# A change to a kernel

A Trainium2 kernel in raw Bass. Each change is traced through the code before it is run; then its result is given, and at the end why.

## The inputs

From the reference program:

~~~python
D_MODEL = 1024
BATCH = 1
SEQ = 2048
DEPTH = 2
DEC_BATCH = 1
DEC_SEQ = 256
PAST_LEN = 128
N_MIXERS = 2
N_ATTN_LAYERS = (DEPTH + 1) // 2
N_FNET_LAYERS = DEPTH // 2
DA_HEADS = 8
DA_HEAD_DIM = D_MODEL // DA_HEADS // 2
DA_V_DIM = 2 * DA_HEAD_DIM
FN_GROUPS = 8
FN_GROUP_DIM = D_MODEL // FN_GROUPS
Q_BLOCK = 128
EPS = 1e-6
SUBLN_EPS = 1e-5
LAMBDA_STD = 0.1
kernel_name = "diffattn_fnet_interleaved_encoder"
_drawn_inputs = setup_inputs
def setup_inputs(seed: int = 0) -> dict:
    key = jax.random.key(seed)
    ks = jax.random.split(key, 16)
    D = D_MODEL
    na, nf = N_ATTN_LAYERS, N_FNET_LAYERS
    nrm = jax.random.normal
    return {
        "x_prompt": nrm(ks[0], (BATCH, SEQ, D), jnp.float32),
        "x_sample": nrm(ks[1], (DEC_BATCH, DEC_SEQ, D), jnp.float32),
        "attn_norm": 1.0 + 0.01 * nrm(ks[2], (na, D), jnp.float32),
        "attn_w_in": nrm(ks[3], (na, D, 4 * D), jnp.float32) * D ** -0.5,
        "attn_lambda_q1": LAMBDA_STD * nrm(ks[4], (na, DA_HEAD_DIM), jnp.float32),
        "attn_lambda_k1": LAMBDA_STD * nrm(ks[5], (na, DA_HEAD_DIM), jnp.float32),
        "attn_lambda_q2": LAMBDA_STD * nrm(ks[6], (na, DA_HEAD_DIM), jnp.float32),
        "attn_lambda_k2": LAMBDA_STD * nrm(ks[7], (na, DA_HEAD_DIM), jnp.float32),
        "attn_subln": 1.0 + 0.01 * nrm(ks[8], (na, DA_V_DIM), jnp.float32),
        "attn_w_out": nrm(ks[9], (na, D, D), jnp.float32) * D ** -0.5,
        "fnet_norm": 1.0 + 0.01 * nrm(ks[10], (nf, D), jnp.float32),
        "fnet_w_in": nrm(ks[11], (nf, D, 2 * D), jnp.float32) * D ** -0.5,
        "fnet_w_out": nrm(ks[12], (nf, D, D), jnp.float32) * D ** -0.5,
        "final_norm": 1.0 + 0.01 * nrm(ks[13], (D,), jnp.float32),
    }
def setup_inputs(seed=0):
    import zlib
    import numpy as np
    out = dict(_drawn_inputs(seed))
    spreads = {}
    factors = {'attn_norm': 5.878,
     'attn_lambda_k1': 3.78,
     'attn_lambda_q2': 3.988,
     'attn_subln': 8.0,
     'fnet_norm': 8.0,
     'final_norm': 5.483}
    for name, (base, spread) in spreads.items():
        noise = np.random.default_rng([zlib.crc32(name.encode()), seed]).standard_normal(out[name].shape)
        drawn = base * np.exp(spread * noise) if base else spread * noise
        out[name] = __import__('jax').numpy.asarray(drawn.astype(out[name].dtype))
    for name, factor in factors.items():
        out[name] = (out[name] * factor).astype(out[name].dtype)
    return out
~~~

## The kernel

This version passes the check below. Parts that the changes do not touch are left out, as marked.

~~~python
import math
from contextlib import ExitStack
import numpy as np
import concourse.bass as bass
from concourse import mybir
F32 = mybir.dt.float32
F32R = mybir.dt.float32r
ALU = mybir.AluOpType
ACT = mybir.ActivationFunctionType
AX_X = mybir.AxisListType.X
P = 128
D = 1024
KB = D // P
S_PROMPT, S_SAMPLE = 2048, 256
T = S_PROMPT + S_SAMPLE
HEADS = 8
HD = 64
GROUP = 512
# ... lines 19 to 32 left out
def f32(ap):
    return ap.bitcast(F32)
class Memory:
# ... lines 36 to 40 left out
    def sb(self, name, shape, dt=F32):
        return self.stack.enter_context(self.nc.sbuf_tensor(f"{self.tag}_{name}", shape, dt))
    def ps(self, name, shape, dt=F32):
        return self.stack.enter_context(self.nc.psum_tensor(f"{self.tag}_{name}", shape, dt))
    def sem(self, name):
        self.sems.append(self.nc.alloc_semaphore(f"{self.tag}_{name}"))
        return self.sems[-1]
# ... lines 48 to 63 left out
def three_pass(pe, out, a_hi, a_lo, b_hi, b_lo, ks, first=True, last=True):
    mm = None
    for n, k in enumerate(ks):
        pe.matmul(out, a_hi(k), b_hi(k), start=first and n == 0, stop=False)
        pe.matmul(out, a_hi(k), b_lo(k), start=False, stop=False)
        mm = pe.matmul(out, a_lo(k), b_hi(k), start=False, stop=last and n == len(ks) - 1)
    return mm
def project_resident(nc, tag, w_dram, norm_dram, ident_dram, sections, source, copies):
    with ExitStack() as stack:
# ... lines 73 to 106 left out
        out_lo = m.sem("out_lo")
# ... lines 108 to 116 left out
        def units(eng):
# ... lines 118 to 132 left out
        with nc.Block() as block:
# ... lines 134 to 183 left out
            def _(pe):
# ... lines 185 to 188 left out
                with pe.Fori(0, NT // 2) as j:
                    for s in range(2):
# ... lines 191 to 193 left out
                        for k in range(KB):
                            mm = pe.transpose(acc[:, 2 * s + k // 4, (k % 4) * P:(k % 4 + 1) * P],
# ... lines 196 to 285 left out
def attend_prompt(nc, qk_hi, qk_lo, v_dram, o_dram, consts, lam_vectors, copies):
    S, NB = S_PROMPT, S_PROMPT // P
    PAIR = 2 * P
    NP = NB // 2
    NC = NB // 4
    HALF = 2 * GROUP
    UNITS = 4 * NB + NC
    RING = 3
    with ExitStack() as stack:
# ... lines 295 to 316 left out
        consts_in = m.sem("consts_in")
# ... lines 318 to 350 left out
        SKIPPED = 2 * NC
# ... lines 352 to 372 left out
        with nc.Block() as block:
            @block.sync
            def _(sp):
# ... lines 376 to 380 left out
                def row(src, h, at, rows, t0, n):
# ... lines 382 to 386 left out
                def load_q(h, g):
                    s, t0 = g % 2, g * PAIR
                    for n in range(2):
# ... lines 390 to 393 left out
                        sp.dma_start(f32(qb[HD:, s, n]), row(consts["penalty"], h, 0, ALIBI, t0, PAIR)).then_inc(q_in[s], 16)
                    sp.dma_start(f32(diag[:, s]), row(consts["diag"], h, 0, P, 0, P)).then_inc(q_in[s], 16)
                def load_v(h):
                    sp.dma_start(vt[:], row(v_dram, h, 0, P, 0, S)).then_inc(v_in, 16)
# ... lines 398 to 404 left out
                def step(h, hs, q):
# ... lines 406 to 413 left out
                    if parts["out"]:
# ... lines 415 to 418 left out
                        sp.dma_start(row(o_dram, prev, 0, P, t0, PAIR), o_out[:, s]).then_inc(o_stored[s], 16)
# ... lines 420 to 431 left out
            def _(pe):
                pe.wait_ge(consts_in, 96)
                def score_half(h, hs, q, j):
# ... lines 435 to 444 left out
                    for c in range(2):
# ... lines 446 to 451 left out
                        mm = pe.matmul(out[:, c], qb[:, s, n, at:at + P], kb[:, hs, n, cols],
                                       start=False, stop=True)
                    mm.then_inc(scores, 1)
                def turn_weights(h, q, c):
# ... lines 456 to 459 left out
                    for x in range(4):
                        k = 4 * c + x
                        mm = pe.transpose(turned[:, x * P:(x + 1) * P], p0[:, (q - 2) % 4, k * P:(k + 1) * P], ident[:])
                    mm.then_inc(turns, 1)
                def turn_v(h, q, c):
# ... lines 465 to 467 left out
                    for x in range(4):
                        k = 4 * c + x
                        mm = pe.transpose(turned[:, x * P:(x + 1) * P], vt[:, k * P:(k + 1) * P], ident[:])
                    mm.then_inc(turns, 1)
                def pair_product(h, q, part):
# ... lines 473 to 475 left out
                    if k0 == 0:
                        last = unit(h, 3, "v", NC - 1) if q == 4 else unit(h, q - 1, "w", NC - 1) if q else UNITS * h - SKIPPED - 1
                        pe.wait_ge(turned_out, last + 1)
                        wait(pe, o_copied, g)
                    for k in range(k0, k0 + 2):
                        mm = pe.matmul(o_acc[:], vv[:, k], wt[:, s, k], start=k == 0, stop=k == NB - 1)
                    if k0 == NB - 2:
                        mm.then_inc(pair_done, 1)
# ... lines 484 to 513 left out
            def _(act):
                lambda_exps(act, lam)
                def take_weights(h, q, c):
                    act.wait_ge(turns, unit(h, q, "w", c) + 1)
                    s, at = ((q - 2) // 2) % 2, (q % 2) * P
                    act.activation(wt[:, s, 4 * c:4 * c + 4, at:at + P], turned[:].rearrange("p (k t) -> p k t", k=4),
                                   ACT.Copy).then_inc(turned_out, 1)
                def take_v(h, q, c):
                    act.wait_ge(turns, unit(h, q, "v", c) + 1)
                    act.activation(vv[:, 4 * c:4 * c + 4], turned[:].rearrange("p (k t) -> p k t", k=4),
                                   ACT.Copy).then_inc(turned_out, 1)
                def exponential(h, q, j):
# ... lines 526 to 528 left out
                    if j == 0 and not (isinstance(h, int) and h == 0 and q < 4):
                        last = unit(h, q - 2, "w", NC - 1) if q >= 2 else unit(h, NB - 2 + q, "w", NC - 1) - UNITS
                        act.wait_ge(turns, last + 1)
# ... lines 532 to 538 left out
                def step(h, hs, q):
# ... lines 540 to 549 left out
                    if parts["out"]:
# ... lines 551 to 554 left out
                        act.activation(o_out[:, s], o_acc[:], ACT.Copy).then_inc(o_copied, 1)
# ... lines 556 to 621 left out
def attend_sample(nc, qk_hi, qk_lo, v_dram, o_dram, consts, lam_vectors):
    S, NB, T0 = S_SAMPLE, S_SAMPLE // P, S_PROMPT
    with ExitStack() as stack:
# ... lines 625 to 648 left out
        consts_in = m.sem("consts_in")
# ... lines 650 to 667 left out
        with nc.Block() as block:
            @block.sync
            def _(sp):
                sp.dma_start(ident[:], consts["ident"]).then_inc(consts_in, 16)
                sp.dma_start(f32(ident_r[:]), consts["ident"]).then_inc(consts_in, 16)
                for s in range(2):
                    for n in range(2):
                        sp.dma_start(f32(kb[HD:, s, n]), consts["position"][:, 0:S]).then_inc(consts_in, 16)
# ... lines 676 to 679 left out
                for h in range(HEADS):
# ... lines 681 to 683 left out
                    for n in range(2):
                        rows = slice(HD * n, HD * n + HD)
                        for dst, src, head in ((ka[0:HD, s, n], qk_hi, HEADS + h), (ka[HD:, s, n], qk_hi, HEADS + h),
                                               (kb[0:HD, s, n], qk_lo, HEADS + h), (qa[0:HD, s, n], qk_hi, h),
                                               (qa[HD:, s, n], qk_lo, h), (qb[0:HD, s, n], qk_hi, h)):
                            sp.dma_start(f32(dst), src[head, rows, T0:T]).then_inc(head_in[s], 16)
                        sp.dma_start(f32(qb[HD:, s, n]), consts["penalty"][h, :, 0:S]).then_inc(head_in[s], 16)
                    sp.dma_start(f32(diag[:, s]), consts["diag"][h]).then_inc(head_in[s], 16)
# ... lines 692 to 699 left out
            def _(pe):
                pe.wait_ge(consts_in, 96)
                for h in range(HEADS + 1):
                    s = h % 2
                    if h < HEADS:
                        pe.wait_ge(head_in[s], 256 * (h // 2 + 1))
                        wait(pe, exps, 4 * (h - 1))
                        for n in range(2):
                            for q in range(NB):
# ... lines 709 to 712 left out
                                mm = pe.matmul(out, qb[:, s, n, at], kb[:, s, n], start=False, stop=True)
                        mm.then_inc(scores, 1)
                        wait(pe, v_lo, h)
                        for k in range(NB):
                            mm = pe.transpose(turned_v[:, k * P:(k + 1) * P], vt[:, s, k * P:(k + 1) * P], ident[:])
                        mm.then_inc(v_turned, 1)
                    if h >= 1:
# ... lines 720 to 722 left out
                        for k in range(NB):
                            for q in range(NB):
                                mm = pe.transpose(turned_w[:, (NB * k + q) * P:(NB * k + q + 1) * P],
                                                  p0[:, s, q, k * P:(k + 1) * P], ident[:])
                        mm.then_inc(w_turned, 1)
# ... lines 728 to 733 left out
            def _(act):
                lambda_exps(act, lam)
                for h in range(HEADS + 1):
                    s = h % 2
                    if h < HEADS:
                        act.wait_ge(v_turned, h + 1)
                        wait(act, o_done, h - 1)
                        act.activation(vh[:, s].rearrange("p k t -> p (k t)"), turned_v[:], ACT.Copy).then_inc(v_hi, 1)
# ... lines 742 to 749 left out
                    if h >= 1:
                        g, s = h - 1, (h - 1) % 2
                        act.wait_ge(w_turned, g + 1)
                        act.activation(wth[:, s].rearrange("p k t -> p (k t)"), turned_w[:], ACT.Copy).then_inc(w_hi, 1)
                        act.wait_ge(o_done, g + 1)
                        wait(act, o_stored[s], 16 * (g // 2))
                        act.activation(o_out[:, s], o_acc[:], ACT.Copy).then_inc(o_copied, 1)
# ... lines 757 to 795 left out
def project_rows(nc, tag, w_dram, branch, gate, residual, out, ident_dram=None, subln=None, columns=None, column_norm=None, final_norm=None):
    HALF_H = KB // 2
    N_UNITS = 2 * N_PAIRS
    SLOTS = 4
    rms = subln is not None
    with ExitStack() as stack:
# ... lines 802 to 831 left out
        consts_in = m.sem("consts_in")
# ... lines 833 to 851 left out
        def part(buffer, n):
            u = n % 2
            return buffer[:, (n // 2) % 2, HALF_H * u:HALF_H * u + HALF_H]
        with nc.Block() as block:
            @block.sync
            def _(sp):
# ... lines 858 to 886 left out
                if rms:
                    sp.dma_start(row_w[:], subln).then_inc(consts_in, 16)
# ... lines 889 to 891 left out
                if rms:
                    sp.dma_start(ident[:], ident_dram).then_inc(consts_in, 16)
                    sp.dma_start(norm_w[:], column_norm).then_inc(consts_in, 16)
                if final_norm is not None:
                    sp.dma_start(fn[:], final_norm.to_broadcast([P, D])).then_inc(consts_in, 16)
# ... lines 897 to 920 left out
            def _(pool):
# ... lines 922 to 926 left out
                for n in range(N_UNITS):
# ... lines 928 to 936 left out
                    pool.tensor_tensor(part(al, n), g_in[:, n % SLOTS], f32(part(ah, n)), ALU.subtract).then_inc(a_lo, 1)
            @block.tensor
            def _(pe):
                pe.wait_ge(consts_set, n_set)
                if columns is not None:
                    pe.wait_ge(consts_in, 16 * n_consts)
                def sum_squares(n):
                    pe.wait_ge(squared, n + 1)
                    wait(pe, rooted, n)
                    for c in range(2):
                        mm = pe.matmul(sums[:, c], ones[:], sq[:, n % 2, c], start=True, stop=True)
                    mm.then_inc(summed, 1)
                def multiply(t, half, heads=range(KB)):
                    s, at, cols = (t // 2) % 2, slice((t % 2) * P, (t % 2) * P + P), slice(half * GROUP, (half + 1) * GROUP)
                    mm = three_pass(pe, acc[:, t % 2, half], lambda k: ah[:, s, k, at], lambda k: al[:, s, k, at],
                                    lambda k: wh[:, k, cols], lambda k: wl[:, k, cols], heads,
                                    first=heads[0] == 0, last=heads[-1] == KB - 1)
                    if heads[-1] == KB - 1:
                        mm.then_inc(products, 1)
# ... lines 956 to 962 left out
                def turn(t):
                    pe.wait_ge(rows_done, t + 1)
                    wait(pe, turns_taken, t)
                    for k in range(KB):
                        mm = pe.transpose(turned[:, k], row_out[:, t % 2, k * P:(k + 1) * P], ident[:])
                    mm.then_inc(turns, 1)
# ... lines 969 to 1003 left out
            def _(act):
# ... lines 1005 to 1013 left out
                def high(n):
                    act.wait_ge(gated, n + 1)
                    wait(act, products, 4 * (n // 2 - 1))
                    act.activation(part(ah, n), g_in[:, n % SLOTS], ACT.Copy).then_inc(a_hi, 1)
# ... lines 1018 to 1031 left out
                def weight(k):
                    act.wait_ge(weights_in[k % SLOTS], 16 * (k // SLOTS + 1))
                    act.activation(wh[:, k], raw[:, k % SLOTS], ACT.Copy).then_inc(w_hi, 1)
# ... lines 1035 to 1093 left out
            def _(dve):
                dve.memset(eps[:, 0:1], SUBLN_EPS).then_inc(consts_set, 1)
                dve.memset(eps[:, 1:2], EPS).then_inc(consts_set, 1)
                if rms:
                    dve.memset(ones[:], 1.0).then_inc(consts_set, 1)
                    dve.wait_ge(consts_in, 16 * n_consts)
# ... lines 1100 to 1112 left out
                def add(t, half):
# ... lines 1114 to 1116 left out
                    rows = x1[:, t % SLOTS, half * GROUP:(half + 1) * GROUP]
                    dve.tensor_tensor(rows, acc[:, t % 2, half], rows, ALU.add).then_inc(added, 1)
# ... lines 1119 to 1156 left out
                else:
                    for k in range(0, KB, 2):
                        weight(k)
                    dve.wait_ge(consts_in, 16 * n_consts)
# ... lines 1161 to 1200 left out
def project_gate(nc, tag, w_dram, h_dram, dest):
    STAGES = 4
    with ExitStack() as stack:
# ... lines 1204 to 1218 left out
        with nc.Block() as block:
# ... lines 1220 to 1263 left out
            def _(act):
# ... lines 1265 to 1270 left out
                for p in range(N_PAIRS):
                    act.wait_ge(h_loaded[p % 2], 16 * (p // 2 + 1))
                    act.activation(xh[:, :, p * PAIR_T:(p + 1) * PAIR_T], h_in[:, p % 2], ACT.Copy).then_inc(x_hi, 1)
# ... lines 1274 to 1292 left out
def fourier_constants():
# ... lines 1294 to 1298 left out
    S, H = S_PROMPT, S_PROMPT // 4
# ... lines 1300 to 1307 left out
    extra = np.zeros((P, H))
    extra[0] = alt * norm
    out["extra"] = extra.astype(np.float32)
    nyq = np.zeros((5, P, 2))
    nyq[:4] = (alt * norm).reshape(4, P, 1)
    nyq[4, 0] = norm
    out["nyquist"] = np.ascontiguousarray(nyq.transpose(1, 0, 2)).astype(np.float32)
    S = S_SAMPLE
# ... lines 1316 to 1319 left out
PAIRS = HEADS // 2
COS_HALF = 2 * P + PAIRS
COS = 2 * COS_HALF
SIN = HEADS * HD
def fourier_layer(nc, h_dram, w_dram, f_dram, consts):
    S, H, TB = S_PROMPT, S_PROMPT // 4, S_PROMPT // 4 // P
    RING = 3
    N_PREP = HEADS
    with ExitStack() as stack:
# ... lines 1329 to 1331 left out
        ac = m.sb("ac", [P, 2, 2 * TB + 1, COS], F32R)
        asn = m.sb("asn", [P, 2, 2 * TB, SIN], F32R)
        slices = m.sb("slices", [P, 4, KB, P + 1])
        mix = m.sb("mix", [P, 4, KB, P])
        ring = m.sb("ring", [P, RING, 2, KB, P], F32R)
        chan = m.sb("chan", [P, 2, P + 2], F32R)
        extra = m.sb("extra", [P, H], F32R)
        nyq = m.sb("nyq", [P, TB + 1, 2], F32R)
        middle = m.sb("middle", [P, 2, KB])
# ... lines 1341 to 1348 stand in the diff
        w_hi, w_lo = m.sem("w_hi"), m.sem("w_lo")
        slice_in = m.sem("slice_in")
        sample_in = [m.sem(f"sample_in{s}") for s in range(2)]
        mixed, folded, middles = m.sem("mixed"), m.sem("folded"), m.sem("middles")
        tile_hi, tile_lo, middle_hi, middle_lo = m.sem("tile_hi"), m.sem("tile_lo"), m.sem("middle_hi"), m.sem("middle_lo")
# ... lines 1354 to 1360 stand in the diff
        low_stored = [m.sem(f"low_stored{s}") for s in range(2)]
        spare = asn[:].rearrange("p a b c -> p (a b c)")
        a_short = spare[:, :4 * (COS + SIN)].rearrange("p (a b c) -> p a b c", a=2, b=2)
        short = spare[:, 4 * (COS + SIN):4 * (COS + SIN) + 8 * S_SAMPLE].rearrange("p (a n b k) -> p a n b k", a=2, n=2, b=2)
        def time_table(part, kind):
            tile = (wc if kind < 2 else ws)[:, part].rearrange("p k c -> p (k c)")[:, :2 * TB * H]
            return tile.rearrange("p (n b k) -> p n b k", n=2, b=TB)[:, kind % 2]
        cos_sums = mix[:].rearrange("p a k t -> p (a k t)").rearrange("p (q n k) -> p q n k", q=PAIRS, n=2)
        results = slices[:].rearrange("p a k t -> p (a k t)")
        def low_tile(q):
            return results[:, 0:S] if q % 2 == 0 else g_more[:]
        high_tile = results[:, S:2 * S]
        nyq_rows = results[0:HEADS, 0:S]
        short_rows = g_more[:].rearrange("p (q n k) -> p q n k", q=PAIRS, n=2)
        cos_tiles = [(kind, j) for j in range(TB) for kind in range(2)]
# ... lines 1376 to 1382 stand in the diff
            [("tile", kind, j) for kind, j in cos_tiles + sin_tiles]
        ring_no = {u: n for n, u in enumerate(ring_users)}
        def banks(unit):
            slot = unit_no[unit] % RING
            return ps[:, 2 * slot:2 * slot + 2]
        def wait_banks(eng, unit):
# ... lines 1389 to 1392 left out
            before = units[n - RING]
            if before[0] in ("short", "tile", "middle"):
                eng.wait_ge(out_lo, rows_units.index(before) + 1)
            elif before[0] == "nyquist":
                eng.wait_ge(nyq_copied, 4)
            elif before[0] == "even":
                eng.wait_ge(x_copied, before[1] + 1)
# ... lines 1400 to 1412 left out
        def ring_tile(user, part):
            return ring[:, ring_no[user] % RING, part]
        def flat(ap):
            return ap.rearrange("p k t -> p (k t)")
        fold_order = [("cos", j) for j in range(TB)] + [("sin", j) for j in reversed(range(TB))]
        loads, mixes = 0, 0
        loaded_by, mixed_by = [], []
        for n, (phase, j) in enumerate(fold_order):
            loads += 0 if n == TB else 4
# ... lines 1422 to 1424 left out
        with nc.Block() as block:
            @block.sync
            def _(sp):
                for part in range(2):
                    sp.dma_start(f32(chan[:, part]), consts["chan"][part]).then_inc(consts_in, 16)
                def load_raw(g):
                    if g >= 4:
                        sp.wait_ge(raw_lo, g - 3)
                    sp.dma_start(slices[:, g % 4].rearrange("p k t -> p (k t)")[:, :D],
                                 w_dram[g * P:(g + 1) * P, :]).then_inc(raw_in[g % 4], 16)
                def tokens(slot, t0, n, arrived):
# ... lines 1436 to 1443 stand in the diff
                    sp.dma_start(f32(short[:, part]),
                                 consts["short"][part].rearrange("n (b p) k -> p n b k", p=P)).then_inc(short_in, 16)
                for s in range(2):
                    sp.wait_ge(raw_lo, N_PREP - 3 + s)
                    tokens(s, S + s * P, P, sample_in[s])
                def load_fold(n):
# ... lines 1450 to 1453 left out
                    else:
                        sp.wait_ge(mixed, mixed_by[n - 1])
                        if n == TB + 1:
                            sp.wait_ge(middles, 2)
                    more = 1 if phase == "cos" and j == TB - 1 else 0
# ... lines 1459 to 1464 left out
                sp.wait_ge(short_taken, 2 * PAIRS)
# ... lines 1466 to 1468 left out
                for e in range(2):
                    rows = slice(HD * e + 1, HD * e + HD)
                    sp.dma_start(by_sign[1, rows, :, S:T], short_rows[rows, :, 1]).then_inc(short_stored, 16)
# ... lines 1472 to 1475 left out
                for n in range(TB + 1, 2 * TB):
                    load_fold(n)
                    if n == TB + 1:
                        sp.wait_ge(products, unit_no[("middle",)] + 1)
                        for part in range(2):
                            for kind in range(2):
                                sp.dma_start(f32(time_table(part, kind)),
                                             consts["time"][part, kind].rearrange("(b p) k -> p b k", p=P)).then_inc(tables_in, 16)
                sp.wait_ge(products, unit_no[("tile",) + sin_tiles[-1]] + 1)
                for part in range(2):
                    for kind in range(2, 4):
                        sp.dma_start(f32(time_table(part, kind)),
                                     consts["time"][part, kind].rearrange("(b p) k -> p b k", p=P)).then_inc(tables_in, 16)
# ... lines 1489 to 1491 left out
                for q in range(PAIRS):
                    sp.wait_ge(f_done, 4 * q + 4)
                    sp.wait_ge(f_ends, 2 * q + 1)
                    sp.dma_start(f_dram[2 * q, :, 0:S], low_tile(q)).then_inc(low_stored[q % 2], 16)
                    sp.wait_ge(f_turned, 3 * q + 3)
                    sp.wait_ge(f_ends, 2 * q + 2)
                    for e in range(2):
                        rows = slice(HD * e + 1, HD * e + HD)
                        sp.dma_start(f_dram[2 * q + 1, rows, 0:S], high_tile[rows]).then_inc(high_stored, 16)
                sp.wait_ge(short_stored, 16 * 5)
                sp.wait_ge(nyq_stored, 32)
                for s in range(2):
                    sp.wait_ge(low_stored[s], 8 * PAIRS)
# ... lines 1505 to 1511 stand in the diff
                    if g >= 2:
                        pe.wait_ge(w_lo, 3 * (g - 1))
                    for k in range(KB):
                        out = ps[:, 4 * (g % 2) + k // 2, (P + 2) * (k % 2):(P + 2) * (k % 2 + 1)]
                        mm = three_pass(pe, out, lambda x: ring_tile(user, 0)[:, k], lambda x: ring_tile(user, 1)[:, k],
                                        lambda x: chan[:, 0], lambda x: chan[:, 1], range(1))
                    mm.then_inc(prepared, 1)
                def cos_rows(unit, hi, lo, rows=P):
                    out = banks(unit)
                    for half in range(2):
                        cols = slice(half * COS_HALF, (half + 1) * COS_HALF)
                        mm = three_pass(pe, out[0:rows, half, :COS_HALF], hi, lo, lambda k: wc[:, 0, k, cols],
                                        lambda k: wc[:, 1, k, cols], range(KB))
                    mm.then_inc(products, 1)
                def sin_rows(unit, hi, lo):
                    three_pass(pe, banks(unit)[:, 0], hi, lo, lambda k: ws[:, 0, k], lambda k: ws[:, 1, k],
                               range(KB)).then_inc(products, 1)
                def short_tile(s):
                    user = ("short", s)
                    pe.wait_ge(tile_lo, s + 1)
                    for part, rows in (("cos", cos_rows), ("sin", sin_rows)):
                        unit = ("short", part, s)
                        wait_banks(pe, unit)
                        rows(unit, lambda k: ring_tile(user, 0)[:, k], lambda k: ring_tile(user, 1)[:, k])
# ... lines 1536 to 1541 left out
                def middle_row():
# ... lines 1543 to 1545 left out
                    cos_rows(unit, lambda k: middle_r[:, 0, k:k + 1], lambda k: middle_r[:, 1, k:k + 1], rows=1)
                def short_transform(q):
                    if q == 0:
                        pe.wait_ge(out_lo, 4)
                        pe.wait_ge(short_in, 32)
# ... lines 1551 to 1553 left out
                    for kind, c0 in ((0, at), (1, COS + P * q)):
                        mm = three_pass(pe, ps[:, 6 + q % 2, kind * S_SAMPLE:(kind + 1) * S_SAMPLE],
                                        lambda b: a_short[:, 0, b, c0:c0 + P], lambda b: a_short[:, 1, b, c0:c0 + P],
                                        lambda b: short[:, 0, kind, b], lambda b: short[:, 1, kind, b], range(2))
                    mm.then_inc(short_done, 1)
                def short_nyquist():
                    pe.wait_ge(short_taken, 2 * PAIRS - 2)
                    def cols(part, b):
                        return a_short[:, part, b, 2 * P:2 * P + HEADS]
                    three_pass(pe, ps[0:HEADS, 6, 0:S_SAMPLE], lambda b: cols(0, b), lambda b: cols(1, b),
                               lambda b: short[:, 0, 0, b], lambda b: short[:, 1, 0, b], range(2)).then_inc(short_done, 1)
                def cos_cols(q, part, b):
                    if q == PAIRS:
# ... lines 1567 to 1589 stand in the diff
                    wait_banks(pe, unit)
                    for kind in range(2):
                        mm = three_pass(pe, banks(unit)[:, kind], lambda b: asn[:, 0, 2 * b + kind, q * P:(q + 1) * P],
                                        lambda b: asn[:, 1, 2 * b + kind, q * P:(q + 1) * P],
                                        lambda b: time_table(0, 2 + kind)[:, b], lambda b: time_table(1, 2 + kind)[:, b], range(TB))
                    mm.then_inc(products, 1)
# ... lines 1596 to 1601 left out
                for q in range(PAIRS):
                    short_transform(q)
                short_nyquist()
                for kind, j in cos_tiles[2:]:
                    tile(kind, j)
# ... lines 1607 to 1623 stand in the diff
                    user = ("prep", g)
                    act.wait_ge(raw_in[g % 4], 16 * (g // 4 + 1))
                    wait_ring(act, user)
                    act.activation(flat(ring_tile(user, 0)), slices[:, g % 4].rearrange("p k t -> p (k t)")[:, :D],
                                   ACT.Copy).then_inc(raw_hi, 1)
                def weights(g):
                    act.wait_ge(prepared, g + 1)
                    src = ps[:, 4 * (g % 2):4 * (g % 2) + 4, :2 * (P + 2)].rearrange("p a (b c) -> p a b c", b=2)
# ... lines 1632 to 1634 left out
                    act.activation(cos[:, :, :, at:at + HD], src[:, :, :, 0:HD], ACT.Copy).then_inc(w_hi, 1)
                    act.activation(cos[:, :, :, mid:mid + 1], src[:, :, :, HD:HD + 1], ACT.Copy).then_inc(w_hi, 1)
                    act.activation(sin[:, :, :, HD * g:HD * g + HD], src[:, :, :, HD + 1:P + 1], ACT.Copy).then_inc(w_hi, 1)
                def short_high(s):
# ... lines 1639 to 1641 left out
                    act.activation(ring_tile(user, 0), slices[:, s, :, 0:P], ACT.Copy).then_inc(tile_hi, 1)
                def high(kind, j):
# ... lines 1644 to 1648 left out
                    act.activation(ring_tile(user, 0), mix[:, 2 + kind % 2], ACT.Copy).then_inc(tile_hi, 1)
                def rows(unit):
# ... lines 1651 to 1658 left out
                    elif unit[0] == "middle":
                        dst, src = ac[0:1, 0, 2 * TB].rearrange("p (h c) -> p h c", h=2), out[0:1, :, :COS_HALF]
                    elif unit[1] < 2:
                        dst, src = ac[:, 0, 2 * unit[2] + unit[1]].rearrange("p (h c) -> p h c", h=2), out[:, :, :COS_HALF]
                    else:
                        act.wait_ge(short_done, PAIRS + 1)
                        dst, src = asn[:, 0, 2 * unit[2] + unit[1] - 2], out[:, 0]
                    act.activation(dst, src, ACT.Copy).then_inc(out_hi, 1)
                def short_cos(q):
                    act.wait_ge(short_done, q + 1)
                    act.activation(short_rows[:, q, 0], ps[:, 6 + q % 2, 0:S_SAMPLE], ACT.Copy).then_inc(evens, 1)
# ... lines 1670 to 1679 left out
                rows(("short", "cos", 0))
                rows(("short", "sin", 0))
                high(1, 0)
                rows(("short", "cos", 1))
                rows(("short", "sin", 1))
                for j in range(1, TB):
                    high(0, j)
                    rows(("tile", 0, j - 1))
                    high(1, j)
                    rows(("tile", 1, j - 1))
                    if j == 1:
                        for q in range(PAIRS):
                            short_cos(q)
                        act.wait_ge(short_done, PAIRS + 1)
                        act.activation(short_nyq[0:HEADS], ps[0:HEADS, 6, 0:S_SAMPLE], ACT.Copy).then_inc(short_nyq_taken, 1)
                act.wait_ge(middles, 1)
                act.activation(middle_r[:, 0], middle[:, 0], ACT.Copy).then_inc(middle_hi, 1)
                high(2, TB - 1)
                rows(("tile", 0, TB - 1))
                high(3, TB - 1)
                rows(("tile", 1, TB - 1))
                rows(("middle",))
                for j in reversed(range(TB - 1)):
                    high(2, j)
                    rows(("tile", 2, j + 1))
                    high(3, j)
                    rows(("tile", 3, j + 1))
                rows(("tile", 2, 0))
                rows(("tile", 3, 0))
                act.wait_ge(products, unit_no[("nyquist",)] + 1)
                out = banks(("nyquist",))
                for n in range(2):
# ... lines 1712 to 1734 stand in the diff
                    user = ("prep", g)
                    dve.wait_ge(raw_hi, g + 1)
                    dve.tensor_tensor(flat(ring_tile(user, 1)), slices[:, g % 4].rearrange("p k t -> p (k t)")[:, :D],
                                      f32(flat(ring_tile(user, 0))), ALU.subtract).then_inc(raw_lo, 1)
                def weights(g):
                    src = ps[:, 4 * (g % 2):4 * (g % 2) + 4, :2 * (P + 2)].rearrange("p a (b c) -> p a b c", b=2)
                    at, mid = HD * g + HEADS * (g // 4), 2 * P + g
                    cos = [wc[:, part].rearrange("p (a b) c -> p a b c", b=2) for part in range(2)]
                    sin = [ws[:, part].rearrange("p (a b) c -> p a b c", b=2) for part in range(2)]
# ... lines 1744 to 1750 left out
                def fold(n):
# ... lines 1752 to 1759 left out
                    if n == 2 * TB - 1:
# ... lines 1761 to 1781 left out
                def take(unit):
# ... lines 1783 to 1802 left out
                    dve.tensor_tensor(lo, src, f32(hi), ALU.subtract).then_inc(out_lo, 1)
                def short_pair(q):
                    dve.wait_ge(evens, q + 1)
# ... lines 1806 to 1845 left out
                for q in range(PAIRS):
                    low = low_tile(q)
                    dve.wait_ge(x_copied, q + 1)
                    dve.wait_ge(products, unit_no[("odd", q)] + 1)
# ... lines 1850 to 1877 left out
def encoder(nc, x_prompt, x_sample, attn_norm, attn_w_in, lq1, lk1, lq2, lk2, attn_subln, attn_w_out,
            fnet_norm, fnet_w_u, fnet_w_gate, fnet_w_out, final_norm, const_in, y_prompt, y_sample):
    def scratch(name, shape):
        return nc.dram_tensor(name, shape, F32, kind="Internal").ap()
    consts = {k: scratch(f"const_{k}", list(v.shape)) for k, v in const_in.items()}
# ... lines 1883 to 1911 left out
        return nc.dram_tensor(name, a.shape, mybir.dt.from_np(a.dtype), kind="ExternalInput").ap()
# ... lines 1913 to 1931 left out
~~~

## The check

Each version is built for the chip and then run in the instruction-level simulator with its race detector on. The run must end, and the outputs must be finite and agree with the reference within bounds. A version can fail by a data race, a semaphore race, a deadlock, NaN or inf, wrong values, a read of memory that it has not written, or a refusal by the build. The simulator fills memory that was never written with NaN and refuses most reads of bytes that still belong to an earlier tile.

## Change 1, to the kernel above

~~~diff
--- before.py
+++ after.py
@@ -1341,8 +1341,9 @@
         middle_r = m.sb("middle_r", [P, 2, KB], F32R)
         g_more = m.sb("g_more", [P, S])
         short_nyq = m.sb("short_nyq", [P, S_SAMPLE])
+        ends = m.sb("ends", [P, 2 * PAIRS])
         ps = m.ps("ps", [P, 8, GROUP])
-        consts_in, tables_in, short_in = m.sem("consts_in"), m.sem("tables_in"), m.sem("short_in")
+        consts_in, ends_in, tables_in, short_in = m.sem("consts_in"), m.sem("ends_in"), m.sem("tables_in"), m.sem("short_in")
         raw_in = [m.sem(f"raw_in{s}") for s in range(4)]
         raw_hi, raw_lo = m.sem("raw_hi"), m.sem("raw_lo")
         prepared = m.sem("prepared")
@@ -1354,7 +1355,7 @@
         products = m.sem("products")
         out_hi, out_lo = m.sem("out_hi"), m.sem("out_lo")
         short_done, short_taken, short_nyq_taken = m.sem("short_done"), m.sem("short_taken"), m.sem("short_nyq_taken")
-        evens, ends, x_copied = m.sem("evens"), m.sem("ends"), m.sem("x_copied")
+        evens, ends_summed, ends_copied, x_copied = m.sem("evens"), m.sem("ends_summed"), m.sem("ends_copied"), m.sem("x_copied")
         nyq_copied = m.sem("nyq_copied")
         f_done, f_ends, f_turned = m.sem("f_done"), m.sem("f_ends"), m.sem("f_turned")
         short_stored, nyq_stored, high_stored = m.sem("short_stored"), m.sem("nyq_stored"), m.sem("high_stored")
@@ -1376,7 +1377,11 @@
         sin_tiles = [(kind, j) for j in reversed(range(TB)) for kind in (2, 3)]
         units = [("short", part, s) for s in range(2) for part in ("cos", "sin")]
         units += [("tile", kind, j) for kind, j in cos_tiles] + [("middle",)] + [("tile", kind, j) for kind, j in sin_tiles]
-        units += [("nyquist",)] + [("even", q) for q in range(PAIRS)] + [("odd", q) for q in range(PAIRS)]
+        time_order = [("even", 0), ("even", 1)]
+        for q in range(2, PAIRS):
+            time_order += [("odd", q - 2), ("even", q)]
+        time_order += [("odd", PAIRS - 2), ("odd", PAIRS - 1)]
+        units += [("nyquist",)] + time_order
         unit_no = {u: n for n, u in enumerate(units)}
         rows_units = [u for u in units if u[0] in ("short", "tile", "middle")]
         ring_users = [("prep", g) for g in range(N_PREP)] + [("short", s) for s in range(2)] + \
@@ -1436,8 +1441,8 @@
                     sp.dma_start(slices[:, slot, :, 0:n], h_dram[:, :, t0:t0 + n].rearrange("k p t -> p k t")).then_inc(arrived, 16)
                 for g in range(4):
                     load_raw(g)
-                sp.dma_start(f32(extra[0:1]), consts["extra"][0:1, :]).then_inc(consts_in, 16)
-                sp.dma_start(f32(nyq[:]), consts["nyquist"]).then_inc(consts_in, 16)
+                sp.dma_start(f32(extra[0:1]), consts["extra"][0:1, :]).then_inc(ends_in, 16)
+                sp.dma_start(f32(nyq[:]), consts["nyquist"]).then_inc(ends_in, 16)
                 for g in range(4, N_PREP):
                     load_raw(g)
                 for part in range(2):
@@ -1505,7 +1510,7 @@
                 sp.wait_ge(high_stored, 32 * PAIRS)
             @block.tensor
             def _(pe):
-                pe.wait_ge(consts_in, 64)
+                pe.wait_ge(consts_in, 32)
                 def prepare(g):
                     user = ("prep", g)
                     pe.wait_ge(raw_lo, g + 1)
@@ -1567,23 +1572,30 @@
                         return ac[:, part, b, 2 * P:2 * P + HEADS]
                     at = P * q + HEADS * (q // 2)
                     return ac[:, part, b, at:at + P]
+                def end_sum(q):
+                    rows = slice(0, P) if q < PAIRS else slice(0, HEADS)
+                    for b in range(TB + 1):
+                        row = slice(0, P) if b < TB else slice(0, 1)
+                        for part in range(2):
+                            mm = pe.matmul(ps[rows, 6 + q // PAIRS, 2 * q:2 * q + 2], cos_cols(q, part, 2 * b)[row], nyq[row, b],
+                                           start=b == 0 and part == 0, stop=b == TB and part == 1)
+                    return mm
                 def even_transform(q):
                     unit = ("even", q) if q < PAIRS else ("nyquist",)
                     rows = slice(0, P) if q < PAIRS else slice(0, HEADS)
                     wait_banks(pe, unit)
                     out = banks(unit)
                     for kind in range(2):
-                        three_pass(pe, out[rows, kind], lambda b: cos_cols(q, 0, 2 * b + kind), lambda b: cos_cols(q, 1, 2 * b + kind),
+                        last = three_pass(pe, out[rows, kind], lambda b: cos_cols(q, 0, 2 * b + kind), lambda b: cos_cols(q, 1, 2 * b + kind),
                                    lambda b: time_table(0, kind)[:, b], lambda b: time_table(1, kind)[:, b],
                                    range(TB), last=kind == 1)
                         if kind == 0:
                             pe.matmul(out[rows, 0], cos_cols(q, 0, 2 * TB)[0:1], extra[0:1], start=False, stop=False)
                             pe.matmul(out[rows, 0], cos_cols(q, 1, 2 * TB)[0:1], extra[0:1], start=False, stop=True)
-                    for b in range(TB + 1):
-                        row = slice(0, P) if b < TB else slice(0, 1)
-                        for part in range(2):
-                            mm = pe.matmul(ps[rows, 6 + q // PAIRS, 2 * q:2 * q + 2], cos_cols(q, part, 2 * b)[row], nyq[row, b],
-                                           start=b == 0 and part == 0, stop=b == TB and part == 1)
+                        else:
+                            mm = last
+                    if q == PAIRS:
+                        mm = end_sum(q)
                     mm.then_inc(products, 1)
                 def odd_transform(q):
                     unit = ("odd", q)
@@ -1607,17 +1619,20 @@
                 middle_row()
                 for kind, j in sin_tiles:
                     tile(kind, j)
+                pe.wait_ge(ends_in, 32)
                 pe.wait_ge(tables_in, 64)
                 pe.wait_ge(out_lo, rows_units.index(("middle",)) + 1)
                 pe.wait_ge(short_nyq_taken, 1)
                 pe.wait_ge(short_taken, 2 * PAIRS)
                 even_transform(PAIRS)
                 for q in range(PAIRS):
-                    even_transform(q)
-                pe.wait_ge(tables_in, 128)
-                pe.wait_ge(out_lo, len(rows_units))
-                for q in range(PAIRS):
-                    odd_transform(q)
+                    mm = end_sum(q)
+                mm.then_inc(ends_summed, 1)
+                for kind, q in time_order:
+                    if (kind, q) == ("odd", 0):
+                        pe.wait_ge(tables_in, 128)
+                        pe.wait_ge(out_lo, len(rows_units))
+                    (even_transform if kind == "even" else odd_transform)(q)
             @block.scalar
             def _(act):
                 def raw(g):
@@ -1712,23 +1727,28 @@
                     act.activation(nyq_rows[:, n:S // 2:2], out[0:HEADS, n], ACT.Copy).then_inc(nyq_copied, 1)
                     act.activation(nyq_rows[:, S - 2 + n:S // 2:-2], out[0:HEADS, n, 1 - n:], ACT.Copy).then_inc(nyq_copied, 1)
                 act.activation(nyq_rows[:, S // 2:S // 2 + 1], ps[0:HEADS, 7, 2 * PAIRS:2 * PAIRS + 1], ACT.Copy).then_inc(nyq_copied, 1)
-                for q in range(PAIRS):
+                act.wait_ge(ends_summed, 1)
+                act.activation(ends[:], ps[:, 6, 0:2 * PAIRS], ACT.Copy).then_inc(ends_copied, 1)
+                act.wait_ge(ends_copied, 1)
+                def take_even(q):
                     act.wait_ge(products, unit_no[("even", q)] + 1)
                     act.activation(cos_sums[:, q], banks(("even", q)), ACT.Copy).then_inc(x_copied, 1)
-                for q in range(PAIRS):
+                def turn_rows(q):
                     if q == 0:
                         act.wait_ge(nyq_stored, 32)
                     if q == 1:
                         act.wait_ge(short_stored, 16 * 5)
                     if q >= 2:
                         act.wait_ge(low_stored[q % 2], 16 * (q // 2))
-                    act.activation(low_tile(q)[:, S // 2:S // 2 + 1], ps[:, 6, 2 * q:2 * q + 1], ACT.Copy).then_inc(f_ends, 1)
+                    act.activation(low_tile(q)[:, S // 2:S // 2 + 1], ends[:, 2 * q:2 * q + 1], ACT.Copy).then_inc(f_ends, 1)
                     wait(act, high_stored, 32 * q)
-                    act.activation(high_tile[:, S // 2:S // 2 + 1], ps[:, 6, 2 * q:2 * q + 1], ACT.Copy).then_inc(f_ends, 1)
+                    act.activation(high_tile[:, S // 2:S // 2 + 1], ends[:, 2 * q:2 * q + 1], ACT.Copy).then_inc(f_ends, 1)
                     act.wait_ge(f_done, 4 * q + 4)
                     act.activation(high_tile[:, 1:S // 2], low_tile(q)[:, S - 1:S // 2:-1], ACT.Copy).then_inc(f_turned, 1)
                     act.activation(high_tile[:, S - 1:S // 2:-1], low_tile(q)[:, 1:S // 2], ACT.Copy).then_inc(f_turned, 1)
                     act.activation(high_tile[:, 0:1], low_tile(q)[:, 0:1], ACT.Copy).then_inc(f_turned, 1)
+                for kind, q in time_order:
+                    (take_even if kind == "even" else turn_rows)(q)
             @block.vector
             def _(dve):
                 def raw(g):
~~~

### Trace

1. Hunks in order.
 - Buffer `ends` [P, 8] is added, with semaphore `ends_in`.
 - Semaphore `ends` is replaced by `ends_summed` and `ends_copied`.
 - `units` gets a tail that interleaves even and odd units through `time_order`.
 - The `extra` and `nyq` loads now increment `ends_in`.
 - The first PE wait drops from 64 to 32 on `consts_in`.
 - `end_sum(q)` is split out of `even_transform`; it writes banks 6 and 7.
 - The PE tail waits on `ends_in`, runs the nyquist unit, then four end sums, then `time_order`.
 - ACT copies bank 6 to `ends`, then interleaves `take_even` with `turn_rows`, which now reads `ends`.

2. Unit numbers. H = 512 and TB = 4. Short units are 0..3, cosine tiles 4..11, middle 12, sine tiles 13..20, nyquist 21. The new tail is even0=22, even1=23, odd0=24, even2=25, odd1=26, even3=27, odd2=28, odd3=29. PE runs nyquist and then loops over the same `time_order`, with one `products` increment per unit. `end_sum` for q<4 increments only `ends_summed`. Does a `products` wait still name its unit? Odd0 waits for 25 and even3 for 28, which match the issue order. The Trainium skill's TensorE page says matmuls complete in program order, so the counts hold.

3. Initial constants. Two `chan` loads give `consts_in` 32, and the `extra` and `nyq` loads give `ends_in` 32. PE's `consts_in` 32 is therefore the full total of the `chan` DMAs, and partial increments of another DMA cannot fill it. `extra` and `nyq` are first read in `even_transform(PAIRS)`, behind `pe.wait_ge(ends_in, 32)`, again a full total. No printed fourier line waits for `consts_in` 64. Closed.

4. Bank reuse, with slot = number % 3.
 - Nyquist has slot 0, banks 0-1. Even0 has banks 2-3 and even1 banks 4-5.
 - Odd0 (24) returns to banks 0-1. Its predecessor is nyquist, and `wait_banks` waits `nyq_copied` 4. The first four nyquist copies are exactly those that read banks 0-1; the fifth reads bank 7.
 - Even2 (25) follows even0 and waits `x_copied` 1. Odd1 (26) follows even1 and waits 2.
 - Even3 (27) follows odd0, which falls to a branch among the left-out lines. The earlier order also needed that branch, since odd3=29 followed odd0=26. It is keyed by the preceding unit.
 - Odd2 (28) follows even2 and waits `x_copied` 3. Odd3 (29) follows odd1, through the same branch.
 - Even0 and even1 follow units 19 and 20 and wait on `out_lo` for those row units.
 
 The visible branches follow `units[n - RING]`, so they adapt to the new list.

5. Banks 6 and 7. `end_sum(4)` writes rows 0:8 of bank 7, columns 8:10. `end_sum(0..3)` writes bank 6 columns 0:2 to 6:8. The preceding waits `short_nyq_taken` 1 and `short_taken` 8 retire the short readers of both banks. Does each `start` in bank 6 damage the preceding sum? The Trainium skill's PSUM page says the first matmul clears accumulation bits over the bank and keeps the data. Groups 0..3 run one after another, each of 10 matmuls, and each is finished before the next starts, so no partial sum is lost.

6. ACT read of bank 6. `ends_summed` rises on the last matmul of `end_sum(3)`, so all eight columns on 128 partitions are written. Later PE work uses banks 0-5. While PE writes bank 6, ACT may be reading banks 0, 1 and 7 for nyquist, which are other banks. The copy `ends[:]` from `ps[:, 6, 0:2 * PAIRS]` is fp32 [128, 8] on both sides. `act.wait_ge(ends_copied, 1)` then orders the same-engine read of `ends`. A DVE read of bank 6 in left-out lines could not race with `end_sum` once it has waited for odd0's product, because the sums precede that product.

7. Even results. For kind 0 the stop matmul is the second `extra` one. For kind 1, `last` holds the result of `three_pass`, and `mm = last` is the final matmul. The keyword `last=kind == 1` is independent of the local name. For q=4, `mm` is the last end-sum matmul, so nyquist's increment covers both its banks and bank 7 column 8, as the fifth nyquist copy needs.

8. Moved odd work. Before odd0, PE waits `tables_in` 128 and `out_lo` for all row units, so `ws` tables and `asn` are complete. Do those waits depend on evens? The last table loads wait for the last sine tile's product, and `out_lo` for DVE takes, neither of which waits for an even unit. The `tables_in` 64 wait has the same producers and position after the sine tiles; the change puts no new table DMA before it.

9. Deadlock walk. ACT order is E0, E1, T0, E2, T1, E3, T2, T3.
 - T0 waits `nyq_stored` 32 and `f_done` 4. DVE's q=0 needs `x_copied` 1 and products 25. PE reaches odd0 with `nyq_copied` 4 and nothing from T0.
 - E2 needs even2, which needs `x_copied` 1. T1 needs `f_done` 8, hence odd1, which needs `x_copied` 2. It also needs `high_stored` 32, whose stores follow `f_turned` 3 and `f_ends` 2 from T0.
 - E3 needs even3, which needs DVE to have finished with odd0, already met by T0.
 - T2 needs odd2 (`x_copied` 3 from E2), `low_stored[0]` 16 and `high_stored` 64, which follow T1's turns.
 - T3 needs `f_done` 16, odd3, `low_stored[1]` 16 and `high_stored` 96. Odd3 needs odd1 consumed. No cycle appears.

10. Lost implications. Odd0's product used to imply that all four evens were finished. DVE q reads `cos_sums[:, q]` and waits `x_copied` q+1 explicitly; ACT's later E2 and E3 write indices 2 and 3 only. `cos_sums` lies in `mix`, whose tile readers finished before nyquist's product. `turn_rows` keeps its storage waits before writing `low_tile` and `high_tile`. DVE's own storage waits before `low_tile` are left out; the evens did not imply a finished DMA or a finished turn in the earlier order either, so the reordering removes no such edge.

11. Names and space. The old semaphore `ends` has no use in a printed line; left-out lines cannot be judged. Printed SBUF buffers, with `wc` and `ws` of 33,280 and 32,768 bytes inferred from their uses, total 206,200 bytes per partition. `ends` adds 32 bytes, giving 206,232 against about 212,992 usable.

12. Weighing. The riskiest new access is odd0 writing banks 0-1 with the evens still pending, closed by `nyq_copied` 4. Next is the early bank 6 sum, closed by `short_taken`, `ends_summed` and `ends_copied`. The residual risk lies in left-out uses of the replaced names and the left-out odd branch. The forecast is that the version passes.

Verdict before the run: it passes the check (chance of passing: 88 in 100).

### Result

The version passed the check. It also gave the right result on a Trainium2 chip.

## Why change 1 passed

A near version failed with a data race:

~~~text
PsumBankConflict: PSUM bank conflict (core 0): PE WRITE(fl_ps) and the earlier Activation READ(fl_ps) both use PSUM bank 6, partitions 0-31, and nothing orders them: the earlier instruction is Activation instruction #1590 and engine PE is only synchronized with Activation instructions through #1587.
Prior Instruction I-16554 : ACT Activation out=[dt.float32@fl_slices_set+3072:[[4128, 128], [1, 1]]] in=[dt.float32@fl_ps_set+3072:[[4096, 128], [1, 1]], 0, 1, 0] func=ActivationFunctionType.Copy  update:S[fl_f_ends]++1
[cut]
~~~

From that version to this one (the hunks that bear on the fault; 2 others are left out):

~~~diff
--- before.py
+++ after.py
@@ -1342,4 +1342,5 @@
         g_more = m.sb("g_more", [P, S])
         short_nyq = m.sb("short_nyq", [P, S_SAMPLE])
+        ends = m.sb("ends", [P, 2 * PAIRS])
         ps = m.ps("ps", [P, 8, GROUP])
         consts_in, ends_in, tables_in, short_in = m.sem("consts_in"), m.sem("ends_in"), m.sem("tables_in"), m.sem("short_in")
@@ -1572,4 +1573,12 @@
                     at = P * q + HEADS * (q // 2)
                     return ac[:, part, b, at:at + P]
+                def end_sum(q):
+                    rows = slice(0, P) if q < PAIRS else slice(0, HEADS)
+                    for b in range(TB + 1):
+                        row = slice(0, P) if b < TB else slice(0, 1)
+                        for part in range(2):
+                            mm = pe.matmul(ps[rows, 6 + q // PAIRS, 2 * q:2 * q + 2], cos_cols(q, part, 2 * b)[row], nyq[row, b],
+                                           start=b == 0 and part == 0, stop=b == TB and part == 1)
+                    return mm
                 def even_transform(q):
                     unit = ("even", q) if q < PAIRS else ("nyquist",)
@@ -1584,9 +1593,8 @@
                             pe.matmul(out[rows, 0], cos_cols(q, 0, 2 * TB)[0:1], extra[0:1], start=False, stop=False)
                             pe.matmul(out[rows, 0], cos_cols(q, 1, 2 * TB)[0:1], extra[0:1], start=False, stop=True)
-                    for b in range(TB + 1):
-                        row = slice(0, P) if b < TB else slice(0, 1)
-                        for part in range(2):
-                            mm = pe.matmul(ps[rows, 6 + q // PAIRS, 2 * q:2 * q + 2], cos_cols(q, part, 2 * b)[row], nyq[row, b],
-                                           start=b == 0 and part == 0, stop=b == TB and part == 1)
+                        else:
+                            mm = last
+                    if q == PAIRS:
+                        mm = end_sum(q)
                     mm.then_inc(products, 1)
                 def odd_transform(q):
@@ -1618,4 +1626,7 @@
                 pe.wait_ge(short_taken, 2 * PAIRS)
                 even_transform(PAIRS)
+                for q in range(PAIRS):
+                    mm = end_sum(q)
+                mm.then_inc(ends_summed, 1)
                 for kind, q in time_order:
                     if (kind, q) == ("odd", 0):
@@ -1717,4 +1728,7 @@
                     act.activation(nyq_rows[:, S - 2 + n:S // 2:-2], out[0:HEADS, n, 1 - n:], ACT.Copy).then_inc(nyq_copied, 1)
                 act.activation(nyq_rows[:, S // 2:S // 2 + 1], ps[0:HEADS, 7, 2 * PAIRS:2 * PAIRS + 1], ACT.Copy).then_inc(nyq_copied, 1)
+                act.wait_ge(ends_summed, 1)
+                act.activation(ends[:], ps[:, 6, 0:2 * PAIRS], ACT.Copy).then_inc(ends_copied, 1)
+                act.wait_ge(ends_copied, 1)
                 def take_even(q):
                     act.wait_ge(products, unit_no[("even", q)] + 1)
@@ -1727,7 +1741,7 @@
                     if q >= 2:
                         act.wait_ge(low_stored[q % 2], 16 * (q // 2))
-                    act.activation(low_tile(q)[:, S // 2:S // 2 + 1], ps[:, 6, 2 * q:2 * q + 1], ACT.Copy).then_inc(f_ends, 1)
+                    act.activation(low_tile(q)[:, S // 2:S // 2 + 1], ends[:, 2 * q:2 * q + 1], ACT.Copy).then_inc(f_ends, 1)
                     wait(act, high_stored, 32 * q)
-                    act.activation(high_tile[:, S // 2:S // 2 + 1], ps[:, 6, 2 * q:2 * q + 1], ACT.Copy).then_inc(f_ends, 1)
+                    act.activation(high_tile[:, S // 2:S // 2 + 1], ends[:, 2 * q:2 * q + 1], ACT.Copy).then_inc(f_ends, 1)
                     act.wait_ge(f_done, 4 * q + 4)
                     act.activation(high_tile[:, 1:S // 2], low_tile(q)[:, S - 1:S // 2:-1], ACT.Copy).then_inc(f_turned, 1)
~~~

PSUM bank 6 is where this could most easily have broken. In the starting kernel all four waits for an even unit's product came before ACT's first read of an end sum in bank 6, so PE had finished every end sum. Interleaving removes that order.

In the near version each `even_transform(q)` still ended with its own sum into `ps[rows, 6 + q // PAIRS, ...]`, while `turn_rows` read `ps[:, 6, 2 * q:2 * q + 1]`. The message names the read: input offset 3072 is 6 × 512, column 0, and output offset 3072 is 2048 + 1024, the `high_tile` copy of q = 0, which increments `f_ends`. No printed PE wait before the sums of even 2 and even 3 covers this `f_ends` copy. The PE write is likely even 2's sum, because PE had passed only `x_copied` 1, at even 2, just before it: #1587 is E0's copy, three before #1590. Disjoint columns do not help: the message faults bank 6, and the Trainium skill's PSUM page says two engines collide per bank and quadrant whatever the columns.

Here PE runs all four `end_sum(q)` before `time_order`, and `mm.then_inc(ends_summed, 1)` marks the last. `act.wait_ge(ends_summed, 1)` orders the single read into `ends`. No PE write to bank 6 follows, and `turn_rows` reads SBUF behind `act.wait_ge(ends_copied, 1)`.

The trace in hindsight. The forecast was right. Step 6 decided it: the sums precede `ends_summed`, later PE work uses banks 0-5, and the same-engine read waits for `ends_copied`. Step 5 closed the earlier bank 6 readers with `short_taken` 8 and `short_nyq_taken` 1. Step 12 ranked the odd 0 reuse of banks 0-1 above bank 6, where the near version broke. One detail of step 9 is false: `low_stored[0]` 16 is the store of `low_tile(0)`, which waits for `f_done` 4 and `f_ends` 1 and so follows T0's end copy, not T1's turns; only `high_stored` 64 follows those. The walk still has no cycle. Recounted: units 21 to 29, ten matmuls per end sum, and 206,200 bytes plus 32. Step 4 (the odd branch), step 6 (a possible DVE read), step 10 (DVE storage waits) and step 11 (uses of old names, table sizes) rested partly on left-out lines; the pass settles these doubts for the checker, and the chip gave the right result.

To carry over. When interleaving transforms with their consumers, check by PSUM bank and quadrant, not by column, whether a small side result is still read by one engine while another engine writes later groups into the same bank.
